# A change to a kernel

A Trainium2 kernel in Tile. Each change is traced through the code before it is run; then its result is given, and at the end why.

## The inputs

From the reference program:

~~~python
D_MODEL = 1024
BATCH = 1
SEQ = 256
DEPTH = 2
GRID_W = 64
CTX_LEN = 256
ROPE_THETA = 10000.0
NORM_EPS = 1e-6
LB_FLOOR = 1e-30
Q_BLOCK = 128
CHUNK = 64
DA_HEADS = 4
DA_QK_DIM = 64
DA_V_DIM = 2 * DA_QK_DIM
HG_HEADS = 4
HG_K_DIM = 64
HG_V_DIM = 64
GD_HEADS = 4
GD_K_DIM = 64
GD_V_DIM = 64
GD_CONV = 3
FFN_CONV = 3
D_FF = 2816
DA_QK_W = DA_HEADS * 2 * DA_QK_DIM
DA_V_W = DA_HEADS * DA_V_DIM
HG_K_W = HG_HEADS * HG_K_DIM
HG_V_W = HG_HEADS * HG_V_DIM
GD_K_W = GD_HEADS * GD_K_DIM
GD_V_W = GD_HEADS * GD_V_DIM
MIX_W = DA_V_W + HG_V_W + GD_V_W
IN_SPLIT = (DA_QK_W, DA_QK_W, DA_V_W, HG_K_W, HG_V_W, 2 * HG_K_W, HG_V_W,
            2 * GD_K_W + GD_V_W, 2 * GD_HEADS, 2 * GD_HEADS, GD_V_W)
IN_COLS = sum(IN_SPLIT)
F32 = jnp.float32
kernel_name = "hybrid_diffattn_hgrn2_gdn_convffn_dit"
_drawn_inputs = setup_inputs
def setup_inputs(seed: int = 0) -> dict:
    key = jax.random.key(seed)
    ks = jax.random.split(key, 24)
    def nrm(k, shape, s):
        return jax.random.normal(k, shape, F32) * s
    dt = jnp.exp(jax.random.uniform(ks[15], (DEPTH, 2, GD_HEADS), F32, math.log(1e-3), math.log(1e-1)))
    return {
        'x': nrm(ks[0], (BATCH, SEQ, D_MODEL), 1.0),
        'c': nrm(ks[1], (BATCH, D_MODEL), 1.0),
        'ctx': nrm(ks[2], (BATCH, CTX_LEN, D_MODEL), 1.0),
        'c_ctx': nrm(ks[3], (D_MODEL,), 1.0),
        'ada_w': nrm(ks[4], (DEPTH, D_MODEL, 6 * D_MODEL), 0.5 * D_MODEL ** -0.5),
        'ada_b': nrm(ks[5], (DEPTH, 6 * D_MODEL), 0.01),
        'norm_g': 1.0 + nrm(ks[6], (DEPTH, 4, D_MODEL), 0.02),
        'w_in': nrm(ks[7], (DEPTH, D_MODEL, IN_COLS), D_MODEL ** -0.5),
        'w_out': nrm(ks[8], (DEPTH, MIX_W, D_MODEL), MIX_W ** -0.5),
        'da_lambda': nrm(ks[9], (DEPTH, 4, DA_QK_DIM), 0.1),
        'da_subln_g': 1.0 + nrm(ks[10], (DEPTH, DA_V_DIM), 0.02),
        'hg_lb_logits': nrm(ks[11], (DEPTH, 2, HG_K_W), 0.1),
        'hg_norm_g': 1.0 + nrm(ks[12], (DEPTH, HG_V_DIM), 0.02),
        'gd_conv_w': nrm(ks[13], (DEPTH, GD_CONV, 2 * GD_K_W + GD_V_W), GD_CONV ** -0.5),
        'gd_a_log': jnp.log(jax.random.uniform(ks[14], (DEPTH, 2, GD_HEADS), F32, 1.0, 16.0)),
        'gd_dt_bias': dt + jnp.log(-jnp.expm1(-dt)),
        'gd_norm_g': 1.0 + nrm(ks[16], (DEPTH, GD_V_DIM), 0.02),
        'ffn_w_up': nrm(ks[17], (DEPTH, D_MODEL, 2 * D_FF), D_MODEL ** -0.5),
        'ffn_conv_w': nrm(ks[18], (DEPTH, FFN_CONV, 2 * D_FF), FFN_CONV ** -0.5),
        'ffn_conv_b': nrm(ks[19], (DEPTH, 2 * D_FF), 0.01),
        'ffn_w_down': nrm(ks[20], (DEPTH, D_FF, D_MODEL), D_FF ** -0.5),
    }
def setup_inputs(seed=0):
    import zlib
    import numpy as np
    out = dict(_drawn_inputs(seed))
    spreads = {}
    factors = {'norm_g': 2.873,
     'da_lambda': 4.228,
     'da_subln_g': 8.0,
     'hg_lb_logits': 8.0,
     'hg_norm_g': 8.0,
     'gd_norm_g': 8.0,
     'ffn_conv_b': 8.0}
    for name, (base, spread) in spreads.items():
        noise = np.random.default_rng([zlib.crc32(name.encode()), seed]).standard_normal(out[name].shape)
        drawn = base * np.exp(spread * noise) if base else spread * noise
        out[name] = jnp.asarray(drawn.astype(out[name].dtype))
    for name, factor in factors.items():
        out[name] = (out[name] * factor).astype(out[name].dtype)
    return out
~~~

## The kernel

This version passes the check below. Parts that the changes do not touch are left out, as marked.

~~~python
import math
from contextlib import ExitStack
import numpy as np
import concourse.bacc as bacc
import concourse.bass as bass
import concourse.tile as tile
from concourse import mybir
from concourse.bass_utils import run_bass_kernel_spmd
F32 = mybir.dt.float32
F32R = mybir.dt.float32r
U32 = mybir.dt.uint32
AF = mybir.ActivationFunctionType
ALU = mybir.AluOpType
AX = mybir.AxisListType
PSUM = bass.MemoryType.PSUM
P = 128
D = 1024
KT = 8
DEPTH = 2
NCTX = 256
NTOK = 512
DFF = 2816
# ... lines 23 to 28 stand in the diff
N_IN = 30
def in_columns():
    base = np.cumsum([0, 512, 512, 512, 256, 256, 512, 256, 768, 8, 8, 256])
    daq, dak, dav, hgq, hgi, hgf, hgg, gdq, ga, gb, gdg = base[:11].tolist()
    starts = [gdq + 128 * i for i in range(6)] + [gdg, gdg + 128]
    starts += [hgq, hgq + 128, hgg, hgg + 128]
    starts += [hgf + 128 * i for i in range(4)] + [hgi, hgi + 128]
    starts += [dak + 128 * i for i in range(4)]
    starts += [dav + 128 * i for i in range(4)]
    starts += [daq + 128 * i for i in range(4)]
    ab = []
    for h2 in range(2):
        for kind in (ga, gb):
            for d in range(2):
                for hp in range(2):
                    ab.append(kind + d * 4 + hp * 2 + h2)
    return starts, ab
V_OFF = {}
_n = 0
for _name, _w in (("g", 32), ("adab", 48), ("subln", 1), ("lbl", 4), ("hgn", 1), ("gdn", 1),
                  ("cw", 18), ("fw", 132), ("fb", 44), ("lam", 256), ("alog", 4), ("dt", 4)):
# ... lines 50 to 54 left out
for _name, _w in (("ident", 128), ("selmean", 128), ("ones", 128), ("bones", 128), ("lf", 128), ("lb", 128),
                  ("perm", 128), ("i64", 64), ("inc2", 128), ("ninc2", 128), ("pstr2", 128),
                  ("hgm", 6 * 64), ("cos", 256), ("sin", 256), ("eps", 1), ("one", 1)):
# ... lines 58 to 60 left out
def constants():
# ... lines 62 to 69 left out
    put("selmean", sm)
    put("ones", 1.0)
# ... lines 72 to 91 left out
    for lev in range(LEVELS):
# ... lines 93 to 95 left out
        hg.append(sib & (rl != jl))
# ... lines 97 to 103 left out
    put("eps", EPS)
# ... lines 105 to 107 left out
def order_of(d):
    return list(range(8)) if d == 0 else [3, 2, 1, 0, 7, 6, 5, 4]
class Kernel:
    def __init__(self, ctx, tc, I, out, dbg=None):
        self.tc, self.nc, self.I, self.out, self.dbg = tc, tc.nc, I, out, dbg
        self.table, self.table_ins, self.members, self.prev_members = None, None, [], []
        E = ctx.enter_context
        self.cp = E(tc.tile_pool(name="cp", bufs=1))
        self.pool = E(tc.tile_pool(name="pool", bufs=1))
# ... lines 117 to 122 stand in the diff
    def pg(self, tag, name, dtype=F32):
        return self.pool.tile([P, 1024], dtype, tag=tag, bufs=self.BUFS[tag], name=self.nm(name))
    def tmp(self, tag, name):
        return self.pool.tile([P, 512], F32, tag=tag, bufs=self.BUFS[tag], name=self.nm(name))
    def small(self, tag, w, bufs=2):
        return self.pool.tile([P, w], F32, tag=f"s{tag}", bufs=bufs, name=self.nm("s" + tag))
    def bank(self, p, name):
        return self.ps[p].tile([P, 512], F32, tag="b", name=self.nm(name))
    def dump(self, name, ap):
        if self.dbg is not None and name in self.dbg:
            self.nc.sync.dma_start(self.dbg[name], ap)
    def _dep(self, ins, names):
        x = getattr(ins, "ins", ins)
# ... lines 136 to 139 left out
    def tables(self, want):
# ... lines 141 to 143 left out
        names = list(self.members)
        if self.table_ins is not None:
            names.append(self.table_ins)
# ... lines 147 to 149 left out
    def act(self, out, in_, func, scale=1.0, bias=None, accum_out=None):
        want = {AF.Exp: "le", AF.Ln: "le", AF.Silu: "silu", AF.Sigmoid: "sig"}.get(func)
        kw = {}
        if bias is not None:
            kw["bias"] = bias
        if accum_out is not None:
            kw["accum_out"] = accum_out
        if want is not None:
            self.tables(want)
        ins = self.nc.scalar.activation(out, in_, func, scale=scale, **kw)
        if want is not None:
            self.members.append(self._dep(ins, [self.table_ins]))
        return ins
    def load_consts(self):
        nc = self.nc
        self.c = self.cp.tile([P, C_N], F32, name="consts")
        self.v = [self.cp.tile([P, V_N], F32, name=f"vec{l}") for l in range(DEPTH)]
        self.cT = self.cp.tile([P, KT, 2], F32, name="cT")
        self.cs = self.cp.tile([P, KT, 32], F32, name="cs")
        nc.sync.dma_start(self.cT, self.I["cT"])
        nc.sync.dma_start(self.c, self.I["consts"])
        nc.sync.dma_start(self.v[0], self.I["vec"][0])
        self.load_x(0)
        nc.vector.memset(self.cs, 0.0)
        self.act(self.cs[:, :, 0:2], self.cT, AF.Silu)
    def load_x(self, ly):
        self.x = []
        for k in range(KT):
            t = self.tmp("r2", "x")
            if ly == 0:
                self.nc.sync.dma_start(t, self.I["xT"][:, k, :])
            else:
                self.nc.sync.dma_start(t[:, NCTX:], self.xs[:, k, :])
            self.x.append(t)
    def C(self, name, a=0, b=None):
        o, w = C_OFF[name]
        return self.c[:, o + a:o + (w if b is None else b)]
    def V(self, ly, name, a=0, b=None):
        o, w = V_OFF[name]
        return self.v[ly][:, o + a:o + (w if b is None else b)]
    def load_raw(self, src, cols):
        raw = self.pg("raw", "raw")
        self.nc.sync.dma_start(raw[:, :cols], src)
        return raw
    def wload(self, src, kg=8, m=128):
        nc = self.nc
        cols = kg * m
        raw = self.load_raw(src, cols)
        hi = self.pg("whi", "whi", F32R)
        lo = self.pg("wlo", "wlo", F32R)
        nc.scalar.copy(hi[:, :cols], raw[:, :cols])
        nc.vector.tensor_sub(lo[:, :cols], raw[:, :cols], hi[:, :cols].bitcast(F32))
        view = lambda t: t[:, :cols].rearrange("p (k m) -> p k m", m=m)
        return view(hi), view(lo)
    def dense(self, ps, w, acts, lo, hi, start=True, stop=True):
        nc = self.nc
        wh, wl = w
        n = len(acts)
        for k in range(n):
            ah, al = acts[k][:, 0, lo:hi], acts[k][:, 1, lo:hi]
            nc.tensor.matmul(ps, wh[:, k, :], ah, start=start and k == 0, stop=False)
            nc.tensor.matmul(ps, wl[:, k, :], ah, start=False, stop=False)
            nc.tensor.matmul(ps, wh[:, k, :], al, start=False, stop=stop and k == n - 1)
    def dense_gen(self, ps, w, acts, lo, hi):
# ... lines 214 to 216 left out
        for k in range(n):
            ah, al = acts[k][:, 0, lo:hi], acts[k][:, 1, lo:hi]
            nc.tensor.matmul(ps, wh[:, k, :], ah, start=k == 0, stop=False)
            nc.tensor.matmul(ps, wl[:, k, :], ah, start=False, stop=False)
            nc.tensor.matmul(ps, wh[:, k, :], al, start=False, stop=k == n - 1)
            if k % 3 == 2:
                yield
    def split_act(self, page, src, lo, hi, eng="v"):
        self.nc.scalar.copy(page[:, 0, lo:hi], src)
        e = self.nc.vector if eng == "v" else self.nc.gpsimd
        e.tensor_sub(page[:, 1, lo:hi], src, page[:, 0, lo:hi].bitcast(F32))
    def act_page(self, tag, name):
# ... lines 229 to 236 stand in the diff
            ps = self.bank("d", "ada")
            for kc in range(4):
                w = self.load_raw(self.I["ada_w"][ly, j, kc], 1024).rearrange("p (k n) -> p k n", k=2)
                for kk in range(2):
                    k = 2 * kc + kk
                    g = k % 4
                    nc.tensor.matmul(ps[32 * g:32 * g + 32, :], self.cs[:, k, :], w[:, kk, :], start=k < 4, stop=k >= 4,
                                     tile_position=(0, 32 * g))
            st = self.tmp("d2", "adas")
            nc.vector.tensor_copy(st, ps)
            ps2 = self.bank("d", "ada2")
            for i in range(4):
                nc.tensor.transpose(ps2[:, 128 * i:128 * i + 128], st[:, i * 128:(i + 1) * 128], self.C("ident"))
            sm = self.small("adr", 8)
            nc.vector.reduce_sum(sm, ps2.rearrange("p (a g s) -> p a s g", a=4, g=4)[:, :, 0:2, :], axis=AX.X)
            nc.vector.tensor_tensor(
                mod[:, 4 * j:4 * j + 4, :], sm.rearrange("p (a s) -> p a s", s=2),
# ... lines 254 to 324 stand in the diff
            nc.scalar.activation(dst, ps, AF.Identity, scale=w3[1], bias=bias)
        dv = dst.rearrange("p (s t) -> p s t", s=n)
# ... lines 327 to 356 stand in the diff
        nc.scalar.activation(sq[:, lo:], o[:, lo:], AF.Square)
        ps2 = self.bank(p, "fin")
        nc.tensor.matmul(ps2[:, lo:], ones, sq[:, lo:], start=True, stop=True)
        self.act(sq[:, lo:], ps2[:, lo:], AF.Ln, scale=inv_n, bias=self.C("eps"))
        self.act(sq[:, lo:], sq[:, lo:], AF.Exp, scale=-0.5)
        nc.vector.scalar_tensor_tensor(o[:, lo:], o[:, lo:], gcol, sq[:, lo:], ALU.mult, ALU.mult)
        if gate is not None:
            nc.vector.tensor_mul(o[:, lo:], o[:, lo:], gate[:, lo:])
        page = self.act_page("g", "mix")
        self.split_act(page, o[:, lo:], lo, NTOK, "g")
        return page
    def bmm(self, pv, L, R, items):
        for n, c in enumerate(items):
            l, r = L(c), R(c)
            for h in (0, 64):
                self.nc.tensor.matmul(pv[h:h + 64, n], l[h:h + 64], r[h:h + 64], start=True, stop=True)
    def gdn_gates(self, ly, ab):
        nc = self.nc
        ps = self.bank("g", "abt")
        pv = ps[:, 0:64].rearrange("p (c j) -> p c j", j=8)
        for c in range(8):
            for h2 in range(2):
                nc.tensor.matmul(pv[64 * h2:64 * h2 + 64, c, :], ab[0:16, 64 * c:64 * c + 64], self.C("ident", 8 * h2, 8 * h2 + 8)[0:16],
# ... lines 380 to 382 left out
        v5 = lambda t: t.rearrange("p (hp hf s c) -> p hp hf s c", hp=2, hf=2, s=2)
        for hp in range(2):
            for d in range(2):
                j = d * 2 + hp
                src = lambda j: pv[:, :, j].rearrange("p (hf c) -> p hf c", hf=2)
                nc.vector.tensor_scalar(v5(a)[:, hp, :, 1 - d, :], src(j), self.V(ly, "dt", j, j + 1), None, ALU.add)
                nc.vector.tensor_copy(v5(beta)[:, hp, :, 1 - d, :], src(4 + j))
        self.act(beta, beta, AF.Exp, scale=-1.0)
        nc.vector.tensor_scalar(beta, beta, 1.0, None, ALU.add)
        nc.vector.reciprocal(beta, beta)
        ng, e, mx = self.small("ng", 4), self.small("sp1", 32), self.small("sp2", 32)
        self.act(ng, self.V(ly, "alog"), AF.Exp)
        nc.vector.tensor_scalar(ng, ng, -1.0, None, ALU.mult)
        nc.vector.tensor_scalar(mx, a, 0.0, None, ALU.max)
        nc.vector.scalar_tensor_tensor(e, mx, -2.0, a, ALU.mult, ALU.add)
        self.act(e, e, AF.Exp)
        self.act(e, e, AF.Ln, bias=self.C("one"))
        nc.vector.tensor_add(mx, mx, e)
        la = self.small("la", 32)
        for hp in range(2):
            for d in range(2):
                j = d * 2 + hp
                nc.vector.tensor_scalar(v5(la)[:, hp, :, 1 - d, :], v5(mx)[:, hp, :, 1 - d, :], ng[:, j:j + 1], None, ALU.mult)
        ps = self.bank("g", "gc")
        pg = ps[:, 0:64]
        lv = la.rearrange("p (q s c) -> p q s c", s=2, c=4)
        nc.tensor.matmul(pg[:, 0:16].rearrange("p (q c) -> p q c", c=4), self.C("lb"), lv[:, :, 0, :], start=True, stop=True)
        nc.tensor.matmul(pg[:, 16:32].rearrange("p (q c) -> p q c", c=4), self.C("lf"), lv[:, :, 1, :], start=True, stop=True)
        nc.tensor.matmul(pg[:, 32:64], self.C("bones"), la, start=True, stop=True)
        gc = self.small("gc", 32)
        nc.vector.tensor_copy(gc.rearrange("p (q s c) -> p s q c", s=2, c=4), pg[:, 0:32].rearrange("p (s q c) -> p s q c", s=2, c=4))
        kd = self.small("kd", 32)
        nc.vector.tensor_tensor(kd, pg[:, 32:64], gc, ALU.subtract)
        nc.vector.tensor_scalar(kd, kd, 0.0, None, ALU.min)
        self.act(kd, kd, AF.Exp)
        be = self.small("be", 32)
        self.act(be, gc, AF.Exp)
        nc.vector.tensor_mul(be, be, beta)
        return dict(la=la, gc=gc, kd=kd, be=be, beta=beta)
    def gdn(self, ly, hp, G, kq, v, last, res):
        nc = self.nc
        k, q = kq[:, 0, :], kq[:, 1, :]
        o = None
        ck = lambda t: t.rearrange("p (c t) -> p c t", t=64)
        i64 = self.C("i64")
        hgm = self.C("hgm").rearrange("p (l t) -> p l t", t=64)
        for t, scale, l in ((k, 1.0, 0), (q, 0.125, NCTX if last else 0)):
            sq = self.tmp("g2", "l2")
            nc.scalar.activation(sq[:, l:], t[:, l:], AF.Square)
            ps = self.bank("g", "l2")
            nc.tensor.matmul(ps[:, l:], self.C("bones"), sq[:, l:], start=True, stop=True)
            self.act(sq[:, l:], ps[:, l:], AF.Ln, bias=self.C("eps"))
            self.act(sq[:, l:], sq[:, l:], AF.Exp, scale=-0.5)
            nc.vector.scalar_tensor_tensor(t[:, l:], t[:, l:], scale, sq[:, l:], ALU.mult, ALU.mult)
        yield
        carry = None
        for hf in range(2):
            out = hf == 1 or not last
            sel = lambda n: G[n][:, 16 * hp + 8 * hf:16 * hp + 8 * hf + 8]
            b64 = lambda n: sel(n).unsqueeze(2).to_broadcast([P, 8, 64])
            s4 = lambda t: t.rearrange("p (s c t) -> p s c t", s=2, t=64)
            m4 = lambda n: self.C(n).rearrange("p (s t) -> p s t", s=2).unsqueeze(2).to_broadcast([P, 2, 4, 64])
            two = lambda ap: ap.unsqueeze(1).to_broadcast([P, 2, 4, 64])
            kc, qc, vc = (ck(t[:, 256 * hf:256 * hf + 256]) for t in (k, q, v))
            pA, pB = self.pg("g", "gA"), self.pg("g", "gB")
            E1, X = pA[:, 0:512], pA[:, 512:1024]
            eG, tok = pB[:, 0:512], pB[:, 512:1024]
            nc.vector.tensor_tensor(s4(E1), m4("inc2"), sel("la").rearrange("p (s c) -> p s c", s=2).unsqueeze(3).to_broadcast([P, 2, 4, 64]), ALU.mult)
            pb = self.bank("g", "gb")
            nc.tensor.matmul(pb, self.C("bones"), E1, start=True, stop=True)
            self.act(eG, pb, AF.Exp)
            nc.vector.tensor_tensor(ck(X), ck(pb), b64("gc"), ALU.subtract)
            yield
            pr = self.bank("g", "rel")
# ... lines 457 to 459 left out
            nc.scalar.copy(tok, pr)
            ktok, vtok = ck(tok[:, 0:256]), ck(tok[:, 256:512])
            yield
            if out:
                for s in range(2):
                    nc.vector.scalar_tensor_tensor(s4(E1)[:, s], s4(X)[:, s], 0.0, m4("ninc2")[:, s], ALU.min, ALU.add)
                self.act(E1, E1, AF.Exp)
            for s in range(2):
                nc.vector.scalar_tensor_tensor(s4(X)[:, s], s4(X)[:, s], 0.0, m4("pstr2")[:, s], ALU.max, ALU.add)
            self.act(X, X, AF.Exp, scale=-1.0)
            nc.gpsimd.tensor_tensor(ck(X), ck(X), b64("beta"), ALU.mult)
# ... lines 471 to 494 left out
            for lev in range(LEVELS):
# ... lines 496 to 512 left out
                ps2 = self.bank("g", "dT")
# ... lines 514 to 538 left out
            for i in range(4):
# ... lines 540 to 547 left out
                ps2 = self.bank("g", "kv")
# ... lines 549 to 552 left out
                dst = pair(Sst, i + 1) if i < 3 else ck(carry)
# ... lines 554 to 592 left out
        for ly in range(DEPTH):
# ... lines 594 to 608 left out
        for hp in range(2):
# ... lines 610 to 620 left out
    def hgrn(self, ly, hp, FK, hi, q, gate, last, res):
        nc = self.nc
        w0 = 4 if last else 0
        lo = 64 * w0
# ... lines 625 to 628 left out
        ps = self.bank("h", "rel")
# ... lines 630 to 653 left out
        ps = scores(lambda w: kd[:, 64 * w:64 * w + 64], lambda w: q[:, 64 * w:64 * w + 64])
# ... lines 655 to 678 left out
        Sv = self.pg("h", "hst").rearrange("p (d w e) -> p d w e", d=2, e=64)
        kt = self.pg("h", "hkt").rearrange("p (d w e) -> p d w e", d=2, e=64)
        for d in range(2):
            ps = self.bank("h", "rel")
            self.bmm(wk(ps), lambda w: K2[:, d, 64 * w:64 * w + 64], lambda w: self.C("i64"), range(8))
            nc.scalar.copy(kt[:, d].rearrange("p w e -> p (w e)"), ps)
            yield
            order = order_of(d)
            ps = self.bank("h", "hu")
            pv = wk(ps)
            self.bmm(pv, lambda w: kt[:, d, w, :], lambda w: vt[:, w, :], range(8))
            for i in range(7):
# ... lines 691 to 693 left out
                else:
                    nc.vector.scalar_tensor_tensor(Sv[:, d, nx, :], Sv[:, d, w, :], Tw[:, 1 - d, w:w + 1], pv[:, w, :], ALU.mult, ALU.add)
            yield
        po = self.bank("h", "ho")
        pv = wk(po)
        sv = wk(Stot)
        for w in range(w0, 8):
            items = [(vt[:, w, :], sv[:, w, :])]
            if w != 0:
                items.append((Sv[:, 0, w, :], Q2[:, 1, 64 * w:64 * w + 64]))
            if w != 3:
                items.append((Sv[:, 1, w, :], Q2[:, 0, 64 * w:64 * w + 64]))
            for n, (l, r) in enumerate(items):
                for h in (0, 64):
                    nc.tensor.matmul(pv[h:h + 64, w, :], l[h:h + 64], r[h:h + 64], start=n == 0, stop=n == len(items) - 1)
        o = self.tmp("h2", "ho")
        nc.scalar.copy(o[:, lo:], po[:, lo:])
        yield
        res[hp] = self.head_end(o, self.V(ly, "hgn"), gate, 1.0 / 64, self.C("bones"), lo, "h", "h2")
        yield
    def da_lambda(self, ly):
        nc = self.nc
        lam_init = 0.8 - 0.6 * math.exp(-0.3 * ly)
        l = self.V(ly, "lam").rearrange("p (a b d) -> p a b d", a=2, b=2)
        pr = self.small("lp", 128, 1).rearrange("p (a d) -> p a d", a=2)
        nc.vector.tensor_tensor(pr, l[:, :, 0, :], l[:, :, 1, :], ALU.mult)
        s = self.small("ls", 2)
        nc.vector.reduce_sum(s, pr, axis=AX.X)
        self.act(s, s, AF.Exp)
        nl = self.cp.tile([P, 1], F32, name=f"nlam{ly}")
        nc.vector.tensor_sub(nl, s[:, 1:2], s[:, 0:1])
        nc.vector.tensor_scalar(nl, nl, -lam_init, None, ALU.add)
        gs = self.cp.tile([P, 1], F32, name=f"subg{ly}")
        nc.vector.tensor_scalar(gs, self.V(ly, "subln"), 1.0 - lam_init, None, ALU.mult)
        return nl, gs
    def da_values(self, dv, vt, h):
        ps = self.bank("a", "vt")
        for tt in range(4):
            self.nc.tensor.transpose(ps[:, 128 * tt:128 * tt + 128], dv[:, 128 * tt:128 * tt + 128], self.C("ident"))
        self.nc.scalar.copy(vt[:, :, 128 * h:128 * h + 128], ps.rearrange("p (t e) -> p t e", e=128))
    def rope(self, t):
        nc = self.nc
        t = t[:, NCTX:]
        ps = self.bank("a", "rope")
        nc.tensor.matmul(ps[:, :256], self.C("perm"), t, start=True, stop=True)
        r = self.tmp("d2", "rope")[:, :256]
        nc.vector.tensor_tensor(r, ps[:, :256], self.C("sin"), ALU.mult)
        nc.vector.tensor_tensor(t, t, self.C("cos"), ALU.mult)
        nc.vector.tensor_tensor(t, t, r, ALU.add)
    def da(self, ly, h, q, k, vt, nl, gs, last, res):
        nc = self.nc
        lo = NCTX if last else 0
        o = self.tmp("r2", "do")
        for s, a, b in self.streams(lo):
            nk = 2 if s == 0 else 4
            wts = []
            for qt in range(2):
                e, rc = [], []
                for m in range(2):
                    ps = self.bank("a", "sc")
# ... lines 754 to 757 left out
                    nc.vector.tensor_scalar(mx, mx, -0.125, None, ALU.mult)
                    em = self.tmp("d2", "em")[:, :128 * nk]
                    sm = self.small("sm", 1, 4)
                    self.act(em, ps[:, :128 * nk], AF.Exp, scale=0.125, bias=mx, accum_out=sm)
                    nc.vector.reciprocal(sm, sm)
                    e.append(em)
                    rc.append(sm)
                nc.vector.tensor_tensor(rc[1], rc[1], nl, ALU.mult)
                nc.vector.tensor_scalar(e[0], e[0], rc[0], None, ALU.mult)
                nc.vector.scalar_tensor_tensor(e[0], e[1], rc[1], e[0], ALU.mult, ALU.add)
                yield
                pt = self.bank("a", "wt")
                for kk in range(nk):
                    nc.tensor.transpose(pt[:, 128 * kk:128 * kk + 128], e[0][:, 128 * kk:128 * kk + 128], self.C("ident"))
                wt = self.tmp("r2", "wt")
                nc.scalar.copy(wt[:, :128 * nk], pt[:, :128 * nk])
                wts.append(wt)
                yield
            po = self.bank("a", "do")
# ... lines 777 to 780 left out
            nc.scalar.copy(o[:, a:b], po[:, :256])
            yield
        res[h] = self.head_end(o, gs, None, 1.0 / 128, self.C("ones"), lo, "a", "r2")
        yield
    def weave(self, *lists):
        gens = [[g, n, 0.0] for g, n in lists]
        while gens:
            x = min(gens, key=lambda x: x[2])
            try:
                next(x[0])
                x[2] += 1.0 / x[1]
            except StopIteration:
                gens.remove(x)
# ... lines 794 to 823 stand in the diff
                        self.da_values(t, vt, i)
        def chain(gs):
            for g in gs:
                yield from g
        go = {}
        self.weave((in_proj(), 22 * 4), *[(self.gdn(ly, hp, G, kq[hp], gv[hp], last, go), 48 + hp) for hp in range(2)])
        for n in ("hq", "hg"):
            for i in range(2):
                t = R[n, i]
                self.act(t[:, qlo:], t[:, qlo:], AF.Silu)
        FK = self.hgrn_gates(ly, [R["hf", i] for i in range(4)])
        nl, gs = self.da_lambda(ly)
        mc = [self.head_end(go[hp], self.V(ly, "gdn"), gg[hp], 1.0 / 64, self.C("bones"), qlo, "g", "r2") for hp in range(2)]
        ma, mb = {}, {}
        gens = [(chain([self.hgrn(ly, hp, FK[hp], R["hi", hp], R["hq", hp], R["hg", hp], last, mb) for hp in range(2)]), 30),
                (chain([self.da(ly, h, R["dq", h], R["dk", h], vt, nl, gs, last, ma) for h in range(4)]), 24 if last else 44)]
        if ly == 0:
            gens.append((self.ada_gen([(0, j) for j in range(4, 12)] + [(1, j) for j in range(12)]), 20))
        self.weave(*gens)
        return [ma[h] for h in range(4)] + [mb[i] for i in range(2)] + mc
    def ada_gen(self, blocks):
# ... lines 845 to 910 stand in the diff
            mix = self.mixers(ly, hT, last)
# ... lines 912 to 922 stand in the diff
    f = lambda a: np.ascontiguousarray(np.asarray(a, dtype=np.float32))
    A = {}
    x, ctx = f(inp["x"])[0], f(inp["ctx"])[0]
    tok = np.concatenate([ctx, x], 0)
    A["xT"] = f(tok.reshape(NTOK, KT, P).transpose(2, 1, 0))
    cc = np.stack([f(inp["c_ctx"]), f(inp["c"])[0]], -1)
    A["cT"] = f(cc.reshape(KT, P, 2).transpose(1, 0, 2))
    A["consts"] = constants()
    starts, ab = in_columns()
    w = f(inp["w_in"]).reshape(DEPTH, KT, P, -1)
    A["w_in"] = f(np.stack([w[..., s:s + 128] for s in starts], 1).transpose(0, 1, 3, 2, 4)).reshape(DEPTH, N_IN, P, 1024)
    A["w_ab"] = f(w[..., ab].transpose(0, 2, 1, 3)).reshape(DEPTH, P, 128)
    w = f(inp["w_out"]).reshape(DEPTH, KT, P, KT, P)
    A["w_out"] = f(w.transpose(0, 3, 2, 1, 4)).reshape(DEPTH, KT, P, 1024)
    w = f(inp["ffn_w_up"]).reshape(DEPTH, KT, P, 44, P)
    A["w_up"] = f(w.transpose(0, 3, 2, 1, 4)).reshape(DEPTH, 44, P, 1024)
    w = f(inp["ffn_w_down"]).reshape(DEPTH, 22, P, KT, P)
    for gi, (f0, fn) in enumerate(GROUPS):
        A[f"w_down{gi}"] = f(w[:, f0:f0 + fn].transpose(0, 3, 2, 1, 4)).reshape(DEPTH, KT, P, fn * P)
    w = f(inp["ada_w"]).reshape(DEPTH, 4, 2, P, 12, 512)
    A["ada_w"] = f(w.transpose(0, 4, 1, 3, 2, 5)).reshape(DEPTH, 12, 4, P, 1024)
# ... lines 944 to 948 left out
    for ly in range(DEPTH):
# ... lines 950 to 955 left out
        put(ly, "cw", np.asarray(inp["gd_conv_w"][ly]).reshape(3, 6, P).transpose(2, 1, 0).reshape(P, 18))
        put(ly, "fw", np.asarray(inp["ffn_conv_w"][ly]).reshape(3, 44, P).transpose(2, 1, 0).reshape(P, 132))
        put(ly, "fb", cols(inp["ffn_conv_b"][ly]))
        put(ly, "lam", np.broadcast_to(np.asarray(inp["da_lambda"][ly]).reshape(1, 256), (P, 256)))
        for name, src in (("alog", "gd_a_log"), ("dt", "gd_dt_bias")):
            a = np.asarray(inp[src][ly]).reshape(2, 2, 2)
            put(ly, name, np.concatenate([np.broadcast_to(a[:, :, h2].reshape(1, 4), (64, 4)) for h2 in range(2)], 0))
    A["vec"] = v
    return A
def build(nc, tc, I, out, dbg=None):
    with ExitStack() as ctx:
        Kernel(ctx, tc, I, out, dbg).run()
def kernel(**inputs):
    arrays = pack(inputs)
    nc = bacc.Bacc("TRN2", target_bir_lowering=False, num_devices=1)
    I = {n: nc.dram_tensor(n, a.shape, mybir.dt.from_np(a.dtype), kind="ExternalInput").ap() for n, a in arrays.items()}
    out = nc.dram_tensor("outT", (P, KT, 256), F32, kind="ExternalOutput").ap()
    with tile.TileContext(nc) as tc:
        build(nc, tc, I, out)
# ... lines 975 to 977 left out
~~~

## The check

Each version is built for the chip and then run in the instruction-level simulator with its race detector on. The run must end, and the outputs must be finite and agree with the reference within bounds. A version can fail by a data race, a semaphore race, a deadlock, NaN or inf, wrong values, a read of memory that it has not written, or a refusal by the build. The simulator fills memory that was never written with NaN and refuses most reads of bytes that still belong to an earlier tile. Tile gives a tile its slot at its first write; tiles of one tag take their slots in the order in which the code first writes them, while other ready work may be reordered; a deadlock over slots is found when the kernel is built.

## Change 1, to the kernel above

~~~diff
--- before.py
+++ after.py
@@ -23,6 +23,7 @@
 GROUPS = [(0, 8), (8, 8), (16, 6)]
 EPS = 1e-6
 LEVELS = 6
+SPLIT = 4
 GD_Q, GD_K, GD_V, GD_G = 0, 2, 4, 6
 HG_Q, HG_G, HG_F, HG_I = 8, 10, 12, 16
 DA_K, DA_V, DA_Q = 18, 22, 26
@@ -117,6 +118,7 @@
         self.ps = {n: E(tc.tile_pool(name=f"ps{n}", bufs=b, space=PSUM)) for n, b in (("d", 2), ("a", 2), ("g", 2), ("h", 2))}
         self.BUFS = {"h": 8, "g": 9, "kq": 2, "r2": 24, "d2": 3, "g2": 3, "h2": 4, "hv": 1, "raw": 4, "whi": 2, "wlo": 2}
         self.uid = 0
+        self.memo, self.mod = {}, {}
     def nm(self, s):
         self.uid += 1
         return f"{s}_{self.uid}"
@@ -229,8 +231,7 @@
         return self.pg(tag, name, F32R).rearrange("p (s t) -> p s t", s=2)
     def ada(self, ly, blocks):
         nc = self.nc
-        if 0 in blocks:
-            self.mod = getattr(self, "mod", {})
+        if ly not in self.mod:
             self.mod[ly] = self.cp.tile([P, 48, 2], F32, name=f"mod{ly}")
         mod = self.mod[ly]
         for j in blocks:
@@ -254,71 +255,77 @@
                 self.V(ly, "adab", 4 * j, 4 * j + 4).unsqueeze(2).to_broadcast([P, 4, 2]), ALU.add)
     def ada_col(self, ly, piece, k, s):
         return self.mod[ly][:, piece * 8 + k, s:s + 1]
-    def ada_scale(self, ly, which):
-        t = self.cp.tile([P, 8, 2], F32, name=f"sc{ly}_{which}")
-        piece = 1 if which == 0 else 4
-        g = self.V(ly, "g", 16 * which, 16 * which + 8).unsqueeze(2).to_broadcast([P, 8, 2])
-        self.nc.vector.scalar_tensor_tensor(t, self.mod[ly][:, piece * 8:piece * 8 + 8, :], 1.0, g, ALU.add, ALU.mult)
-        return t
+    def ada_scale(self, ly, which, half):
+        key = "sc", ly, which, half
+        if key not in self.memo:
+            t = self.cp.tile([P, 4, 2], F32, name=f"sc{ly}_{which}_{half}")
+            c = 8 * (1 if which == 0 else 4) + 4 * half
+            g = self.V(ly, "g", 16 * which + 4 * half, 16 * which + 4 * half + 4).unsqueeze(2).to_broadcast([P, 4, 2])
+            self.nc.vector.scalar_tensor_tensor(t, self.mod[ly][:, c:c + 4, :], 1.0, g, ALU.add, ALU.mult)
+            self.memo[key] = t
+        return self.memo[key]
     def ada_gate(self, ly, which):
-        t = self.cp.tile([P, 8, 2], F32, name=f"gt{ly}_{which}")
-        piece = 2 if which == 0 else 5
-        g = self.V(ly, "g", 16 * which + 8, 16 * which + 16).unsqueeze(2).to_broadcast([P, 8, 2])
-        self.nc.vector.tensor_tensor(t, self.mod[ly][:, piece * 8:piece * 8 + 8, :], g, ALU.mult)
-        return t
+        if ("gt", ly, which) not in self.memo:
+            t = self.cp.tile([P, 8, 2], F32, name=f"gt{ly}_{which}")
+            piece = 2 if which == 0 else 5
+            g = self.V(ly, "g", 16 * which + 8, 16 * which + 16).unsqueeze(2).to_broadcast([P, 8, 2])
+            self.nc.vector.tensor_tensor(t, self.mod[ly][:, piece * 8:piece * 8 + 8, :], g, ALU.mult)
+            self.memo["gt", ly, which] = t
+        return self.memo["gt", ly, which]
     def streams(self, lo):
         return [(s, 256 * s, 256 * s + 256) for s in range(2) if 256 * s >= lo]
     def sumsq_begin(self):
         return self.bank("a", "ss")
-    def sumsq_add(self, ps, k, src, lo):
-        sq = self.tmp("d2", "sq")
-        self.nc.scalar.activation(sq[:, lo:], src, AF.Square)
+    def sumsq_add(self, ps, k, src, a, b):
+        sq = self.tmp("g2", "sq")
+        self.nc.scalar.activation(sq[:, a:b], src, AF.Square)
         g = k % 4
-        self.nc.tensor.matmul(ps[32 * g:32 * g + 32, lo:], self.C("ones", 0, 32), sq[:, lo:], start=k < 4, stop=k >= 4,
+        self.nc.tensor.matmul(ps[32 * g:32 * g + 32, a:b], self.C("ones", 0, 32), sq[:, a:b], start=k < 4, stop=k >= 4,
                               tile_position=(0, 32 * g))
-    def sumsq_end(self, ps, lo):
-        s1 = self.tmp("d2", "ss1")
-        self.nc.vector.tensor_copy(s1[:, lo:], ps[:, lo:])
+    def sumsq_end(self, ps, a, b):
+        nc = self.nc
+        s1 = self.tmp("h2", "ss1")
+        nc.vector.tensor_copy(s1[:, a:b], ps[:, a:b])
         ps2 = self.bank("a", "ss2")
-        self.nc.tensor.matmul(ps2[:, lo:], self.C("selmean"), s1[:, lo:], start=True, stop=True)
-        return self.rstd(ps2[:, lo:], 1.0, lo)
-    def rstd(self, ps, scale, lo=0, w=None):
-        w = NTOK - lo if w is None else w
-        r = self.tmp("d2", "rstd")
-        ln = self.tmp("d2", "ln")
-        self.act(ln[:, lo:lo + w], ps, AF.Ln, scale=scale, bias=self.C("eps"))
-        self.act(r[:, lo:lo + w], ln[:, lo:lo + w], AF.Exp, scale=-0.5)
+        nc.tensor.matmul(ps2[:, a:b], self.C("selmean"), s1[:, a:b], start=True, stop=True)
+        r = self.tmp("h2", "rstd")
+        self.act(s1[:, a:b], ps2[:, a:b], AF.Ln, bias=self.C("eps"))
+        self.act(r[:, a:b], s1[:, a:b], AF.Exp, scale=-0.5)
         return r
-    def norm_mod(self, ly, which, lo):
-        nc = self.nc
-        A = self.ada_scale(ly, which)
+    def norm_x(self, a, b, tag="d2"):
         ps = self.sumsq_begin()
         for k in range(KT):
-            self.sumsq_add(ps, k, self.x[k][:, lo:], lo)
-        r = self.sumsq_end(ps, lo)
-        pages = []
+            self.sumsq_add(ps, k, self.x[k][:, a:b], a, b)
+        r = self.sumsq_end(ps, a, b)
         for k in range(KT):
-            t = self.tmp("d2", "hm")
-            nc.vector.tensor_mul(t[:, lo:], self.x[k][:, lo:], r[:, lo:])
-            for s, a, b in self.streams(lo):
-                nc.vector.tensor_scalar(t[:, a:b], t[:, a:b], A[:, k, s:s + 1], self.ada_col(ly, 0 if which == 0 else 3, k, s),
-                                        ALU.mult, ALU.add)
-            pgs = self.act_page("h", "h")
-            self.split_act(pgs, t[:, lo:], lo, NTOK, "g" if k % 2 else "v")
-            pages.append(pgs)
-        return pages
-    def residual(self, ly, which, ys, r, lo):
-        nc = self.nc
+            t = self.tmp(tag, "xn")
+            self.nc.vector.tensor_mul(t[:, a:b], self.x[k][:, a:b], r[:, a:b])
+            yield t
+    def norm_mod(self, ly, which, pages, k, t, a, b):
+        nc = self.nc
+        A = self.ada_scale(ly, which, k // 4)
+        for s, c, d in self.streams(a):
+            if c < b:
+                nc.scalar.activation(t[:, c:d], t[:, c:d], AF.Identity, scale=A[:, k % 4, s:s + 1],
+                                     bias=self.ada_col(ly, 0 if which == 0 else 3, k, s))
+        self.split_act(pages[k], t[:, a:b], a, b, "g" if k % 2 else "v")
+    def norm_all(self, ly, which, pages, a, b):
+        for k, t in enumerate(self.norm_x(a, b)):
+            self.norm_mod(ly, which, pages, k, t, a, b)
+    def new_pages(self):
+        return [self.act_page("h", "h") for k in range(KT)]
+    def residual(self, ly, which, ys, ss, s, a, b):
+        nc = self.nc
+        r = self.sumsq_end(ss, a, b)
         G = self.ada_gate(ly, which)
         for k in range(KT):
             t = self.tmp("d2", "rs")
             e = nc.gpsimd if k % 2 else nc.vector
-            e.tensor_mul(t[:, lo:], ys[k][:, lo:], r[:, lo:])
-            for s, a, b in self.streams(lo):
-                nc.vector.scalar_tensor_tensor(self.x[k][:, a:b], t[:, a:b], G[:, k, s:s + 1], self.x[k][:, a:b], ALU.mult, ALU.add)
-    def conv3(self, dst, ps, lo, w3, bias):
-        nc = self.nc
-        n = (NTOK - lo) // 256
+            e.tensor_mul(t[:, a:b], ys[k][:, a:b], r[:, a:b])
+            nc.vector.scalar_tensor_tensor(self.x[k][:, a:b], t[:, a:b], G[:, k, s:s + 1], self.x[k][:, a:b], ALU.mult, ALU.add)
+    def conv3(self, dst, ps, w3, bias):
+        nc = self.nc
+        n = dst.shape[1] // 256
         if bias is None:
             nc.scalar.activation(dst, ps, AF.Copy, scale=w3[1])
         else:
@@ -327,30 +334,29 @@
         pv = ps.rearrange("p (s t) -> p s t", s=n)
         nc.vector.scalar_tensor_tensor(dv[:, :, 1:], pv[:, :, :255], w3[0], dv[:, :, 1:], ALU.mult, ALU.add)
         nc.vector.scalar_tensor_tensor(dv[:, :, :255], pv[:, :, 1:], w3[2], dv[:, :, :255], ALU.mult, ALU.add)
-    def proj_tile(self, ly, idx, hT, lo):
-        w = self.wload(self.I["w_in"][ly, idx], 8, 128)
-        ps = self.bank("d", "in")
-        self.dense(ps[:, lo:], w, hT, lo, NTOK)
-        return ps
     def proj_copy(self, ly, idx, hT, lo):
         w = self.wload(self.I["w_in"][ly, idx], 8, 128)
         ps = self.bank("d", "in")
         yield from self.dense_gen(ps[:, lo:], w, hT, lo, NTOK)
         dst = self.tmp("r2", "raw")
-        if idx % 2:
-            self.nc.scalar.copy(dst[:, lo:], ps[:, lo:])
-        else:
-            self.nc.vector.tensor_copy(dst[:, lo:], ps[:, lo:])
+        self.evac(idx, dst[:, lo:], ps[:, lo:])
         self.proj_out = dst
         yield
-    def proj_gd(self, ly, idx, hT, lo, dst):
-        ps = self.proj_tile(ly, idx, hT, lo)
+    def evac(self, idx, dst, src):
+        if idx % 2:
+            self.nc.scalar.copy(dst, src)
+        else:
+            self.nc.vector.tensor_copy(dst, src)
+    def proj_part(self, ly, idx, hT, a, b, dst, bank="d"):
+        w = self.wload(self.I["w_in"][ly, idx], 8, 128)
+        ps = self.bank(bank, "in")
+        self.dense(ps[:, a:b], w, hT, a, b)
         if idx < GD_G:
-            self.conv3(dst[:, lo:], ps[:, lo:], lo, [self.V(ly, "cw", 3 * idx + j, 3 * idx + j + 1) for j in range(3)], None)
-            self.act(dst[:, lo:], dst[:, lo:], AF.Silu)
+            self.conv3(dst[:, a:b], ps[:, a:b], [self.V(ly, "cw", 3 * idx + j, 3 * idx + j + 1) for j in range(3)], None)
+        elif idx < HG_Q:
+            self.act(dst[:, a:b], ps[:, a:b], AF.Silu)
         else:
-            self.act(dst[:, lo:], ps[:, lo:], AF.Silu)
-        return dst
+            self.evac(idx, dst[:, a:b], ps[:, a:b])
     def head_end(self, o, gcol, gate, inv_n, ones, lo, p, tag):
         nc = self.nc
         sq = self.tmp(tag, "fsq")
@@ -794,30 +800,43 @@
     def mixers(self, ly, hT, last):
         nc = self.nc
         qlo = NCTX if last else 0
-        w = self.wload(self.I["w_ab"][ly], 8, 16)
-        ps = self.bank("d", "ab")
-        self.dense(ps[0:16, :], w, hT, 0, NTOK)
         ab = self.tmp("r2", "ab")
-        nc.vector.tensor_copy(ab[0:16], ps[0:16, :])
-        kq, gv, gg = [], [], []
+        kq = [self.pg("kq", "kq").rearrange("p (s t) -> p s t", s=2) for hp in range(2)]
+        gv = [self.tmp("r2", "gv") for hp in range(2)]
+        gg = [self.tmp("r2", "gg") for hp in range(2)]
+        R = {}
+        if last:
+            for i in range(2):
+                R["dk", i] = self.tmp("r2", "raw")
+            R["dv", 0] = self.tmp("r2", "raw")
+        tiles = []
         for hp in range(2):
-            t = self.pg("kq", "kq").rearrange("p (s t) -> p s t", s=2)
-            self.proj_gd(ly, GD_K + hp, hT, 0, t[:, 0, :])
-            self.proj_gd(ly, GD_Q + hp, hT, qlo, t[:, 1, :])
-            kq.append(t)
-            gv.append(self.proj_gd(ly, GD_V + hp, hT, 0, self.tmp("r2", "gv")))
-        for hp in range(2):
-            gg.append(self.proj_gd(ly, GD_G + hp, hT, qlo, self.tmp("r2", "gg")))
+            tiles += [(GD_K + hp, kq[hp][:, 0, :]), (GD_Q + hp, kq[hp][:, 1, :]), (GD_V + hp, gv[hp])]
+        tiles += [(GD_G + hp, gg[hp]) for hp in range(2)]
+        banks = iter("aahhg" if ly == 0 else "")
+        for a, b in ((0, 256), (256, 512)) if last else ((0, 512),):
+            w = self.wload(self.I["w_ab"][ly], 8, 16)
+            ps = self.bank("g", "ab")
+            self.dense(ps[0:16, a:b], w, hT, a, b)
+            nc.vector.tensor_copy(ab[0:16, a:b], ps[0:16, a:b])
+            extra = [(DA_K, R["dk", 0]), (DA_K + 1, R["dk", 1]), (DA_V, R["dv", 0])] if last else []
+            for n, (idx, dst) in enumerate(tiles + extra):
+                if a >= qlo or idx // 2 not in (GD_Q // 2, GD_G // 2):
+                    self.proj_part(ly, idx, hT, a, b, dst, "d" if n < 2 else next(banks, "d"))
+        for idx, dst in tiles:
+            if idx < GD_G:
+                l = qlo if idx // 2 == GD_Q // 2 else 0
+                self.act(dst[:, l:], dst[:, l:], AF.Silu)
         G = self.gdn_gates(ly, ab)
         vt = self.pool.tile([P, 4, 512], F32, tag="vt", bufs=1, name=self.nm("vt"))
-        R = {}
         def in_proj():
             for n, base, cnt, lo in (("dk", DA_K, 4, 0), ("dv", DA_V, 4, 0), ("dq", DA_Q, 4, qlo),
                                      ("hf", HG_F, 4, 0), ("hi", HG_I, 2, 0), ("hq", HG_Q, 2, qlo), ("hg", HG_G, 2, qlo)):
                 for i in range(cnt):
-                    yield from self.proj_copy(ly, base + i, hT, lo)
-                    t = self.proj_out
-                    R[n, i] = t
+                    if (n, i) not in R:
+                        yield from self.proj_copy(ly, base + i, hT, lo)
+                        R[n, i] = self.proj_out
+                    t = R[n, i]
                     if n in ("dk", "dq"):
                         self.rope(t)
                     elif n == "dv":
@@ -845,66 +864,87 @@
         for ly, j in blocks:
             self.ada(ly, [j])
             yield
-    def out_proj(self, ly, mix, lo):
-        nc = self.nc
-        ys = [None] * KT
+    def out_proj(self, ly, mix, s, a, b):
+        nc = self.nc
+        ys = self.ys
         ss = self.sumsq_begin()
         for m in range(KT):
             w = self.wload(self.I["w_out"][ly, m])
             ps = self.bank("d", "op")
-            self.dense(ps[:, lo:], w, mix, lo, NTOK)
-            ys[m] = self.tmp("r2", "y")
-            nc.vector.tensor_copy(ys[m][:, lo:], ps[:, lo:])
-            self.sumsq_add(ss, m, ps[:, lo:], lo)
-        r = self.sumsq_end(ss, lo)
-        self.residual(ly, 0, ys, r, lo)
+            self.dense(ps[:, a:b], w, mix, a, b)
+            nc.vector.tensor_copy(ys[m][:, a:b], ps[:, a:b])
+            self.sumsq_add(ss, m, ps[:, a:b], a, b)
+        self.residual(ly, 0, ys, ss, s, a, b)
+    def ffn_up(self, ly, f, half, hT, a, b, u):
+        ft = half * 22 + f
+        w = self.wload(self.I["w_up"][ly, ft])
+        ps = self.bank("d", "up")
+        self.dense(ps[:, a:b], w, hT, a, b)
+        self.conv3(u[:, a:b], ps[:, a:b], [self.V(ly, "fw", 3 * ft + j, 3 * ft + j + 1) for j in range(3)],
+                   self.V(ly, "fb", ft, ft + 1))
+    def ffn_gate(self, us, lo):
+        self.act(us[0][:, lo:], us[0][:, lo:], AF.Silu)
+        self.nc.gpsimd.tensor_mul(us[0][:, lo:], us[0][:, lo:], us[1][:, lo:])
+        page = self.act_page("g", "gT")
+        self.split_act(page, us[0][:, lo:], lo, NTOK, "g")
+        return page
     def ffn(self, ly, hT, lo):
         nc = self.nc
-        ys = [self.tmp("r2", "yf") for m in range(KT)]
-        ss = None
+        ys = None
         for gi, (f0, fn) in enumerate(GROUPS):
             gT = []
-            for f in range(f0, f0 + fn):
-                us = []
+            f = f0
+            if gi == 0 and lo == 0:
+                us = [[self.tmp("r2", "u") for half in range(2)] for i in range(SPLIT)]
+                for s, a, b in self.streams(lo):
+                    for i in range(SPLIT):
+                        for half in range(2):
+                            self.ffn_up(ly, i, half, hT, a, b, us[i][half])
+                gT = [self.ffn_gate(u, lo) for u in us]
+                f = SPLIT
+            for f in range(f, f0 + fn):
+                us = [self.tmp("r2", "u") for half in range(2)]
                 for half in range(2):
-                    ft = half * 22 + f
-                    w = self.wload(self.I["w_up"][ly, ft])
-                    ps = self.bank("d", "up")
-                    self.dense(ps[:, lo:], w, hT, lo, NTOK)
-                    u = self.tmp("r2", "u")
-                    self.conv3(u[:, lo:], ps[:, lo:], lo, [self.V(ly, "fw", 3 * ft + j, 3 * ft + j + 1) for j in range(3)],
-                               self.V(ly, "fb", ft, ft + 1))
-                    us.append(u)
-                self.act(us[0][:, lo:], us[0][:, lo:], AF.Silu)
-                nc.gpsimd.tensor_mul(us[0][:, lo:], us[0][:, lo:], us[1][:, lo:])
-                page = self.act_page("g", "gT")
-                self.split_act(page, us[0][:, lo:], lo, NTOK, "g")
-                gT.append(page)
-            if gi == len(GROUPS) - 1:
-                ss = self.sumsq_begin()
-            for m in range(KT):
-                w = self.wload(self.I[f"w_down{gi}"][ly, m], fn)
-                ps = self.bank("d", "dn")
-                self.dense(ps[:, lo:], w, gT, lo, NTOK)
-                if gi == 0:
-                    nc.vector.tensor_copy(ys[m][:, lo:], ps[:, lo:])
-                else:
-                    nc.vector.tensor_tensor(ys[m][:, lo:], ys[m][:, lo:], ps[:, lo:], ALU.add)
-                if ss is not None:
-                    self.sumsq_add(ss, m, ys[m][:, lo:], lo)
-        r = self.sumsq_end(ss, lo)
-        self.residual(ly, 1, ys, r, lo)
+                    self.ffn_up(ly, f, half, hT, lo, NTOK, us[half])
+                gT.append(self.ffn_gate(us, lo))
+            if ys is None:
+                ys = [self.tmp("r2", "yf") for m in range(KT)]
+            end = gi == len(GROUPS) - 1
+            if end:
+                nxt = self.new_pages() if ly == 0 else None
+            for s, a, b in self.streams(lo) if end else ((None, lo, NTOK),):
+                if end:
+                    ss = self.sumsq_begin()
+                for m in range(KT):
+                    w = self.wload(self.I[f"w_down{gi}"][ly, m], fn)
+                    ps = self.bank("d", "dn")
+                    self.dense(ps[:, a:b], w, gT, a, b)
+                    if gi == 0:
+                        nc.vector.tensor_copy(ys[m][:, a:b], ps[:, a:b])
+                    else:
+                        nc.vector.tensor_tensor(ys[m][:, a:b], ys[m][:, a:b], ps[:, a:b], ALU.add)
+                    if end:
+                        self.sumsq_add(ss, m, ys[m][:, a:b], a, b)
+                if end:
+                    self.residual(ly, 1, ys, ss, s, a, b)
+                    if ly == 0:
+                        self.norm_all(ly + 1, 0, nxt, a, b)
+        return nxt
     def run(self):
         nc = self.nc
         self.xs = nc.dram_tensor("x_spill", (P, KT, 256), F32, kind="Internal").ap()
         self.load_consts()
-        self.ada(0, range(0, 4))
+        xn = list(self.norm_x(0, NTOK, "r2"))
+        hT = self.new_pages()
+        for h in range(2):
+            self.ada(0, [h, h + 2])
+            for k in range(4 * h, 4 * h + 4):
+                self.norm_mod(0, 0, hT, k, xn[k], 0, NTOK)
         nc.sync.dma_start(self.v[1], self.I["vec"][1])
         self.hgrn_lb()
         for ly in range(DEPTH):
             last = ly == DEPTH - 1
             lo = NCTX if last else 0
-            hT = self.norm_mod(ly, 0, 0)
             if ly:
                 for k in range(KT):
                     nc.sync.dma_start(self.xs[:, k, :], self.x[k][:, NCTX:])
@@ -912,11 +952,12 @@
             self.load_x(ly)
             for i, p in enumerate(mix):
                 self.dump(f"mix{i}_{ly}", p.bitcast(F32))
-            self.out_proj(ly, mix, lo)
-            for k in range(KT):
-                self.dump(f"x1_{k}_{ly}", self.x[k])
-            hT = self.norm_mod(ly, 1, lo)
-            self.ffn(ly, hT, lo)
+            hT = self.new_pages()
+            self.ys = [self.tmp("r2", "y") for m in range(KT)]
+            for s, a, b in self.streams(lo):
+                self.out_proj(ly, mix, s, a, b)
+                self.norm_all(ly, 1, hT, a, b)
+            hT = self.ffn(ly, hT, lo)
         for k in range(KT):
             nc.sync.dma_start(self.out[:, k, :], self.x[k][:, NCTX:])
 def pack(inp):
~~~

### Trace

1. The hunks in order.
 - `SPLIT = 4` is a constant.
 - `self.memo, self.mod = {}, {}` adds two dictionaries; `ada` now creates `mod{ly}` under `ly not in self.mod`.
 - `ada_scale` becomes two [P,4,2] halves, memoised; `ada_gate` is memoised.
 - The sum of squares takes a column range a:b, with temporaries on tags g2 and h2.
 - `norm_x`, `norm_mod`, `norm_all` and `new_pages` split the norm; pages use tag h (8 slots).
 - `residual` works on one stream; `conv3` takes n from `dst.shape[1]`.
 - `proj_part` and `evac` replace `proj_tile` and `proj_gd`.
 - `mixers` allocates targets up front, uses other PSUM pools in layer 0, and runs two passes in layer 1.
 - `out_proj`, `ffn` and `run` work per stream; `ffn` returns the next layer's pages.

2. Modulation columns: are they written before they are read? Block j writes `mod[:, 4*j:4*j+4]`. `run` calls `self.ada(0, [h, h + 2])`.
 - h=0 writes columns 0..3 and 8..11. `ada_scale(0,0,0)` reads columns 8..11, and `ada_col` piece 0 reads k=0..3.
 - h=1 writes 4..7 and 12..15, which k=4..7 and half 1 read from c=12.
 - For which=1, c is 32 or 36, blocks 8 and 9; the shift piece 3 is blocks 6 and 7; gates are blocks 4, 5, 10 and 11. The weave of layer 0 issues `range(4, 12)` and all 12 blocks of layer 1 before `out_proj`.
 
 `ada_scale(1, 0, half)` is first called at the end of layer 0's ffn, after those blocks. The memo therefore holds a tile computed from complete columns. The g slice `16*which + 4*half` has width 4, matching the tile.

3. Does memoising a tile in `cp` (bufs=1) risk two tiles on one slot? Names are unique: `sc{ly}_{which}_{half}`. `vec0` and `vec1` are made on one line and live together in that pool, so names separate the slots. Space: four tiles of 64 B become eight of 32 B; no growth.

4. Sum of squares. For a=0, b=256: k=0..3 write quadrant g with `start=k < 4`, and k=4..7 add with start False. The Trainium skill's PSUM page says that a first matmul clears bits for the bank across the quadrants it writes. Each quadrant has one starting matmul per bank tile, and each stream calls `sumsq_begin` anew, so no start destroys another sum. The copy reads `ps[:, a:b]`, all four quadrants, all written. The second matmul reads `s1[:, a:b]`; Ln then overwrites `s1`, a tracked write after read. Pool a holds `ss` and `ss2`, two of two; the next `ss` waits for the older one, whose last read is the copy earlier in the code. That closes.

5. `norm_x` as a generator. With d2 (3 slots), tile k is yielded, consumed by `norm_mod`, then k+1 is made, so one is live by code order. The tag `"r2"` in `run` keeps eight `xn` beside eight `x`: 16 of 24.
 `norm_mod` with a=0, b=256: streams are (0,0,256) and (1,256,512); `if c < b` drops the second. With a=256 only stream 1 appears. With 0..512 both appear. `A[:, k % 4, s:s + 1]` is [P,1], a legal per-partition scale for ACT, and the bias is too. Value: x·r·A + shift, the same as before.

6. h pages. `new_pages` only names tiles; slots come at first write in `split_act`.
 - Layer 0 `out_proj`: the new eight are first written after all mixers code, whose hT and hgrn pages have had their last readers by then.
 - `nxt`: first written in `norm_all` at stream 0 in the last group, after `ffn_up` for f=21, the last reader of the old hT. Eight of eight become free.
 
 Stream 1 then fills columns 256:512 of the same pages before mixers of layer 1 reads them. No cycle.

7. `residual` per stream. Stream 0 changes `x[k][:, 0:256]`, and the following `norm_all` reads exactly those columns. Stream 1 touches 256:512. `ys[m]` is multiplied only in a:b, which the preceding loop wrote. In ffn, group 0 copies 0:512, group 1 adds once, and group 2 adds per stream: each column is added once per group. The GpSimd multiply has only SBUF operands.

8. r2 in out_proj and ffn, layer 0: x 8 + y 8 = 16. In the split part x 8 + u 8 = 16, as y is dead. For f=4..7, two u more at a time after the gates. `yf` is made after group 0's gates: 8 + 8 + 2 = 18. All under 24. g pages: at most 8 per group of 9 slots; page two of group 1 waits on a group 0 page, whose last read is in the earlier down loop. Fine.
 `f = SPLIT` then `range(4, 8)`: f=0..7 are each made once, in order, so gT matches `w_down0`. In layer 1 lo=256 skips the split branch and f starts at f0. `nxt` is None there and the return is defined.

9. `conv3`: a 256-wide slice gives n=1, a 512-wide one n=2. The taps stop at 255 within each stream, so the split does not change the boundary. `ffn_up` passes columns `3*ft+j` and bias `ft` as before.

10. mixers, layer 0: one pass 0:512. n=0,1 use pool d; n=2..6 take a, a, h, h, g; n=7 takes the default d. Each bank is read out before the gates. All pools are fp32 [P,512], so any holds the output. Whether the readers collide with PE is a tracked dependency on that tile.

11. mixers, layer 1. Pass (0,256), qlo=256: `idx // 2` of 0 (GD_Q) and 3 (GD_G) are skipped; K (1) and V (2) run, with 18, 19 (9) and 22 (11) as extras. Pass (256,512) runs all. Could the deferred Silu read unwritten columns? `l = qlo` for GD_Q gives 256:512, written in pass two; K and V are 0:512, written in both. gg gets its Silu in `proj_part` on 256:512 only, and `head_end` uses `gate[:, lo:]` with lo=256. `ab[0:16]` is filled in both halves before `gdn_gates`. The q norm starts at NCTX.
 Extras: 18, 19 and 22 fall to `evac`, since they are ≥ 8. `in_proj` finds ("dk",0), ("dk",1), ("dv",0), skips the projection, and still ropes or transposes t. Rope reads 256:512, and da_values all 512, both written.

12. r2 in the weave of layer 1, whose interleaving shifts by three tiles. Named live tiles: gv 2, gg 2, dk 4, dq 4, hf 4, hi 2, hq 2, hg 2 = 22; ab is dead and dv dies at its transposes, before the later ones exist. That leaves two for gdn outputs, if they use this tag; gdn's allocation lines are left out. The early dk and dv tiles belong to the same set, so the peak does not rise, whatever the interleave.

13. x over the layer border: `norm_all(1, ...)` reads x at the end of ffn; the spill DMAs of `x[k][:, NCTX:]` follow, before mixers. `load_x(1)` fills 256:512 and only stream 1 is used later. The removed `rstd` and `proj_tile` have no caller in the printed lines.

14. Weighing: the riskiest new access is the write of `nxt` in the eight h slots during the last down group. It is closed by the up projections' having read hT earlier in the code. The next is the partial fill of kq and gg in layer 1, closed by `l = qlo` for kq and by `gate[:, lo:]` with lo=256 for gg. No fault follows from any step, so the forecast is a pass; the remaining risk lies in slot pressure from omitted gdn lines.

Verdict before the run: it passes the check (chance of passing: 88 in 100).

### Result

The version passed the check.

## Why change 1 passed

A near version read memory that it had not written, or went out of bounds:

~~~text
RuntimeError: Attempt to read data for sbuf tensor mod0_157 (id: 45) accessed memory that's uninitialized
~~~

From that version to this one:

~~~diff
--- before.py
+++ after.py
@@ -256,14 +256,13 @@
     def ada_col(self, ly, piece, k, s):
         return self.mod[ly][:, piece * 8 + k, s:s + 1]
-    def ada_scale(self, ly, which):
-        if ("sc", ly, which) not in self.memo:
-            t = self.cp.tile([P, 8, 2], F32, name=f"sc{ly}_{which}")
-            piece = 1 if which == 0 else 4
-            g = self.V(ly, "g", 16 * which, 16 * which + 8).unsqueeze(2).to_broadcast([P, 8, 2])
-            for k in (0, 4):
-                self.nc.vector.scalar_tensor_tensor(t[:, k:k + 4], self.mod[ly][:, piece * 8 + k:piece * 8 + k + 4, :], 1.0, g[:, k:k + 4],
-                                                    ALU.add, ALU.mult)
-            self.memo["sc", ly, which] = t
-        return self.memo["sc", ly, which]
+    def ada_scale(self, ly, which, half):
+        key = "sc", ly, which, half
+        if key not in self.memo:
+            t = self.cp.tile([P, 4, 2], F32, name=f"sc{ly}_{which}_{half}")
+            c = 8 * (1 if which == 0 else 4) + 4 * half
+            g = self.V(ly, "g", 16 * which + 4 * half, 16 * which + 4 * half + 4).unsqueeze(2).to_broadcast([P, 4, 2])
+            self.nc.vector.scalar_tensor_tensor(t, self.mod[ly][:, c:c + 4, :], 1.0, g, ALU.add, ALU.mult)
+            self.memo[key] = t
+        return self.memo[key]
     def ada_gate(self, ly, which):
         if ("gt", ly, which) not in self.memo:
@@ -305,8 +304,8 @@
     def norm_mod(self, ly, which, pages, k, t, a, b):
         nc = self.nc
-        A = self.ada_scale(ly, which)
+        A = self.ada_scale(ly, which, k // 4)
         for s, c, d in self.streams(a):
             if c < b:
-                nc.scalar.activation(t[:, c:d], t[:, c:d], AF.Identity, scale=A[:, k, s:s + 1],
+                nc.scalar.activation(t[:, c:d], t[:, c:d], AF.Identity, scale=A[:, k % 4, s:s + 1],
                                      bias=self.ada_col(ly, 0 if which == 0 else 3, k, s))
         self.split_act(pages[k], t[:, a:b], a, b, "g" if k % 2 else "v")
~~~

The easiest place to break is `run`, where `self.ada(0, [h, h + 2])` is followed at once by `norm_mod` for four values of k.

After h=0, `mod0` holds only columns 0..3 and 8..11. Blocks 1 and 3, traced at h=1, write 4..7 and 12..15.

In the near version the first `norm_mod` call built the whole scale tile. Its `for k in (0, 4)` loop read `mod` columns 8..11 and then 12..15. No earlier traced instruction had written the second group, so no dependency could hold that read back. The message names `mod0_157` as uninitialized. It prints no columns, but at that call 12..15 are the only unwritten ones the code reads.

The passing version keys the memo on `half`, and `c = 8 * (1 if which == 0 else 4) + 4 * half` limits the read to 8..11 for half 0. `self.ada_scale(ly, which, k // 4)` first asks for half 1 at k=4, after blocks 1 and 3. `A[:, k % 4, s:s + 1]` matches the four-column tile.

The deciding rule is the check's: memory never written must as a rule not be read. Splitting the read into two instructions, as the near version did, does not help when both are issued before the second producer.

On a chip. No chip run of this version is shown, and a pass in the simulator leaves that open.

The trace in hindsight. The forecast was right. Step 2 decided it: it pairs h=0 with columns 8..11 and h=1 with 12..15, which is the dependency the near version broke. 

Step 14 ranks the `nxt` slots and the partial fill of kq and gg as riskiest, and omits the half-by-half scale that the near run shows to be the fragile place.

Step 12 rests on left-out gdn lines and an "if they use this tag". The pass settles that doubt about r2 slots for the build. It also settles, in the simulator, step 10's open point about bank readers in the borrowed PSUM pools.

To carry over. When a producer is split so that consumers start after its first part, check that every helper called at the first consumer, above all a memoised one, reads only the columns already written in code order.
